# A change to a kernel

A Trainium2 kernel in raw Bass. Each change is traced through the code before it is run; then its result is given, and at the end why.

## The inputs

From the reference program:

~~~python
D_MODEL = 1024
BATCH = 1
SEQ = 256
DEPTH = 2
CTX_LEN = 256
GRID_W = 64
EPS = 1e-6
BR_WIDTH = D_MODEL // 2
N_BRANCH = 3
DA_SUB = 64
DA_VDIM = 2 * DA_SUB
DA_HEADS = BR_WIDTH // DA_VDIM
DA_QK = DA_HEADS * 2 * DA_SUB
BLOCK_Q = 128
ROPE_BASE = 10000.0
ROPE_NF = DA_SUB // 4
HY_WIDTH = BR_WIDTH
HY_SHORT = 3
HY_BANDS = 16
HY_EMB = 1 + 2 * HY_BANDS
HY_HIDDEN = 64
HY_TARGET = 1e-2
HY_FAST_DECAY = 0.3
HY_SLOW_DECAY = 1.5
HY_MIN_DECAY = math.log(HY_TARGET) / HY_SLOW_DECAY
HY_MAX_DECAY = math.log(HY_TARGET) / HY_FAST_DECAY
GM_WIDTH = BR_WIDTH
GM_GROUPS = 8
GM_CHUNK = 128
COL_K = 0
COL_V = COL_K + DA_QK
COL_Q = COL_V + BR_WIDTH
COL_GA = COL_Q + DA_QK
COL_HY = COL_GA + BR_WIDTH
COL_GB = COL_HY + 3 * HY_WIDTH
COL_GM = COL_GB + BR_WIDTH
COL_GC = COL_GM + 2 * GM_WIDTH
COL_MG = COL_GC + BR_WIDTH
COL_END = COL_MG + N_BRANCH * D_MODEL
N_HEADS = 16
HEAD_DIM = 64
ATTN_DIM = N_HEADS * HEAD_DIM
ROT_DIM = HEAD_DIM // 4
ROPE_THETA = 500000.0
D_FF = 2816
def setup_inputs(seed=0):
    out = dict(first_inputs(seed))
    for name, value in second_inputs(seed + 1).items():
        if name != "x":
            out[name + "_2"] = value
    return out
def setup_inputs(seed=0):
    import zlib
    import numpy as np
    out = dict(_drawn_inputs(seed))
    spreads = {}
    factors = {'da_lambda': 5.81,
     'da_subln': 4.72,
     'hy_short_b': 3.471,
     'gm_ln_g': 8.0,
     'gm_ln_b': 8.0,
     'gm_bs': 2.708,
     'ffn1_norm_2': 5.003,
     'mix_norm_2': 7.568,
     'ffn2_norm_2': 5.536,
     'kv_norm_2': 8.0,
     'final_norm_2': 2.722}
    for name, (base, spread) in spreads.items():
        noise = np.random.default_rng([zlib.crc32(name.encode()), seed]).standard_normal(out[name].shape)
        drawn = base * np.exp(spread * noise) if base else spread * noise
        out[name] = __import__('jax').numpy.asarray(drawn.astype(out[name].dtype))
    for name, factor in factors.items():
        out[name] = (out[name] * factor).astype(out[name].dtype)
    return out
~~~

## The kernel

This version passes the check below. Parts that the changes do not touch are left out, as marked.

~~~python
import math
from contextlib import ExitStack
import concourse.bass as bass
import numpy as np
from concourse import mybir
F32 = mybir.dt.float32
F32R = mybir.dt.float32r
ALU = mybir.AluOpType
ACT = mybir.ActivationFunctionType
AX_X = mybir.AxisListType.X
P = 128
T = 256
TT = T // P
D = 1024
KD = D // P
BR = 512
KB = BR // P
# ... lines 18 to 20 left out
HEADS_A, SUB = 4, 64
HEADS_B, HD = 16, 64
SLOT = 1024
RING = 5
AHEAD = 3
SEG = 3 * P
BLOCK = 4
UNITS = 4
# ... lines 29 to 69 left out
def build(nc, weights, x_in, ctx_in, cond_in, cols_in, consts_in, filter_consts_in, layer_in, filter_in, lam_in, tail_in, out):
# ... lines 71 to 110 left out
    with ctx:
        def sb(name, shape, dt=F32):
            return ctx.enter_context(nc.sbuf_tensor(name, shape, dt))
        def sem(name):
            return ctx.enter_context(nc.semaphore(name))
        PS = ctx.enter_context(nc.psum_tensor("PS", [P, 8, 512], F32))
        ring_at = -(-nc.sbuf_base // 32) * 32
        raw = sb("raw", [P, RING, SLOT])
        w_lo = nc.alloc_sbuf_tensor_at("w_lo", [P, RING, SLOT], F32R, offset=ring_at)
        w_hi = sb("w_hi", [P, RING, SLOT], F32R)
        x = sb("x", [P, KD, T])
        cx = sb("cx", [P, KD, T])
        h_hi = sb("h_hi", [P, KD, T], F32R)
        h_lo = sb("h_lo", [P, KD, T], F32R)
# ... lines 125 to 141 left out
        ones = sb("ones", [P, P])
        share = sb("share", [P, P])
        eps = sb("eps", [P, 1])
        c_act = cols[:, 0:KD * 32].rearrange("p (k m) -> p k m", k=KD)
        mod_raw = sb("mod_raw", [P, 48])
        ada_sums = sb("ada_sums", [P, 48])
        mod = sb("mod", [P, DEPTH, 24, 2])
# ... lines 149 to 155 stand in the diff
            return cols[:, a:a + n]
        def const(name):
            a, b = const_at[name]
            return consts[:, a:b]
# ... lines 160 to 165 left out
        def scratch(a, n):
            return arena[:, a:a + n]
# ... lines 168 to 172 left out
        branch_out = scratch(4608, 2048).rearrange("p (k t) -> p k t", k=KD)
# ... lines 174 to 218 left out
        xt = cx[:, :, :].rearrange("p (t a) c -> p t (a c)", t=TT)
        silu = scratch(0, 512).rearrange("p (t n) -> p t n", t=TT)
        act_f = scratch(512, 512).rearrange("p (f t n) -> p f t n", f=2, t=TT)
# ... lines 222 to 227 stand in the diff
        probs2 = scratch(6656, 4 * SEG).rearrange("p (b h n) -> p b h n", b=2, h=2)
        probs2_t = scratch(8192, 4 * SEG).rearrange("p (b h n) -> p b h n", b=2, h=2)
        rope_cos = scratch(9728, 256).rearrange("p (t h e) -> p t h e", t=TT, h=8)
        rope_sin = scratch(9984, 256).rearrange("p (t h e) -> p t h e", t=TT, h=8)
        unit_sq = [scratch(0, 512), scratch(512, 512), scratch(9728, 512), scratch(10240, 512)]
# ... lines 233 to 261 left out
        lam = stat[:, 76:77]
        wden = stat[:, 80:82]
        x_ss = stat[:, 56:60]
# ... lines 265 to 270 stand in the diff
        neg_lam = by_layer[:, :, 0:1]
        subln_g = by_layer[:, :, 1:2]
# ... lines 273 to 279 left out
        raw_loaded = [sem(f"raw_loaded{r}") for r in range(RING)]
        w_hi_ready = sem("w_hi_ready")
        w_lo_ready = sem("w_lo_ready")
        w_used = sem("w_used")
# ... lines 284 to 314 left out
        src_ready = sem("src_ready")
        sq_ready = sem("sq_ready")
        ms_groups = sem("ms_groups")
        ms_copied = sem("ms_copied")
        ms_ready = sem("ms_ready")
        rt_ready = sem("rt_ready")
        norm_v = sem("norm_v")
        norm_hi = sem("norm_hi")
        norm_lo = sem("norm_lo")
# ... lines 324 to 359 left out
        merge_added = sem("merge_added")
        sel_ready = sem("sel_ready")
# ... lines 362 to 367 stand in the diff
        x_ms_ready = sem("x_ms_ready")
        x_rt_ready = sem("x_rt_ready")
        rstd_units = sem("rstd_units")
        unit_turned = sem("unit_turned")
        unit_gained = sem("unit_gained")
        unit_hi = sem("unit_hi")
        unit_lo = sem("unit_lo")
# ... lines 375 to 402 left out
        def f32(ap):
            return ap.bitcast(F32)
# ... lines 405 to 420 left out
        def merged_half(p, half):
            s = slice(4 * half, 4 * half + 4)
            if p == 0:
                return g_hi[:, s, :], g_lo[:, s, :]
            if half == 1:
                return h_hi[:, s, :], h_lo[:, s, :]
            return first_hi, first_lo
# ... lines 428 to 431 left out
        def NORM_BANK(nid):
            return {0: 3, 2: 1, 4: 1}.get(nid, 2)
        def normed_of(nid_lo):
            return sq_behind if nid_lo == 0 else normed
        def squares_of(nid):
            return sq_behind if nid < 5 else sq
# ... lines 438 to 507 left out
        def _(pool):
# ... lines 509 to 513 left out
            def energy_sums(l):
# ... lines 515 to 517 left out
                nc.gpsimd.tensor_tensor(h_sq[l][:, 0, 0, :], h_sq[l][:, 0, 0, :], h_sq[l][:, 0, 1, :], ALU.add).then_inc(fil_energy, 1)
            def spectrum_pairs(l):
# ... lines 520 to 523 left out
                nc.gpsimd.tensor_tensor(spec[:, l, :, 1, :], parts[l][:, :, 0, :], parts[l][:, :, 1, :],
                                        ALU.subtract).then_inc(spec_pair, 1)
# ... lines 526 to 543 left out
            pool.wait_ge(src_ready, 16)
            pool.wait_ge(spec_ready, 1)
# ... lines 546 to 551 stand in the diff
        def _(pe):
            def mm3(dst, hi, lo, m_hi_, m_lo_, first, last, **kw):
# ... lines 554 to 556 left out
            def slot_ready(c):
                pe.wait_ge(w_lo_ready, c + 1)
            def project(c, dst, tiles=None, hi=h_hi, lo=h_lo, nk=KD, inside=None):
                slot_ready(c)
                r = c % RING
                for kk in range(nk):
                    if tiles is not None:
                        pe.wait_ge(*tiles(kk))
# ... lines 565 to 569 left out
                mm.then_inc(w_used, 1)
# ... lines 571 to 575 left out
            def pair_by_rows(c, bank, tiles):
                r = [(c + s_) % RING for s_ in range(2)]
                for kk in range(KD):
                    pe.wait_ge(*tiles(kk))
                    w = slice(kk * P, kk * P + P)
                    for s_ in range(2):
# ... lines 582 to 585 left out
                        if kk == KD - 1:
                            mm.then_inc(w_used, 1)
            def token_pair(c, bank, hi=h_hi, lo=h_lo, tiles=None, between=None):
                for half in range(2):
                    slot_ready(c + half)
                    r = (c + half) % RING
                    for t in range(TT):
                        tok = slice(t * P, t * P + P)
                        for j in range(4):
                            kk, w = 4 * half + j, slice(j * T, (j + 1) * T)
                            if tiles is not None and t == 0:
                                pe.wait_ge(*tiles(kk))
                            mm = mm3(PS[:, bank, t * T:(t + 1) * T], hi[:, kk, tok], lo[:, kk, tok], w_hi[:, r, w], w_lo[:, r, w],
                                     kk == 0 and t == 0, kk == KD - 1, skip_group_check=True)
# ... lines 600 to 615 stand in the diff
                for kk in range(KD):
                    pe.wait_ge(sq_ready, 4 * MS_ORDER.index(nid) + kk // 2 + 1)
# ... lines 618 to 621 left out
            def norm_total(nid):
                pe.wait_ge(ms_copied, MS_ORDER.index(nid) + 1)
                pe.matmul(PS[:, NORM_BANK(nid), 0:T], share[:, :], rt, start=True, stop=True).then_inc(ms_ready, 1)
# ... lines 625 to 850 left out
            def turn_merged(p, half, t):
                pe.wait_ge(merge_added, 8 * p + 4 * half + 2 + t + 1)
                for j in range(4):
                    mm = pe.transpose(PS[:, 6 + t, j * P:(j + 1) * P],
                                      merged[:, t, half, j * P:(j + 1) * P], const("ident"))
                mm.then_inc(m_turned, 1)
            def merged_sum(p, c, dst, half, first):
                r = c % RING
                hi, lo = merged_half(p, half)
# ... lines 860 to 865 left out
            def branch_sum(p, j):
# ... lines 867 to 870 left out
                if j == 0:
# ... lines 872 to 877 left out
                    pe.wait_ge(m_lo, 4 * p + 4)
                    for s_ in range(2):
                        merged_sum(p, c + s_, dst[s_], 1, False).then_inc(w_used, 1)
                else:
                    for s_ in range(2):
                        slot_ready(c + s_)
                        merged_sum(p, c + s_, dst[s_], 0, s_ == 0)
                        merged_sum(p, c + s_, dst[s_], 1, False).then_inc(w_used, 1)
# ... lines 886 to 888 left out
            def ctx_values(j, between=None):
                pe.wait_ge(src_ready, 4 * OUT_EVENT[1] + 3 + j)
                token_pair(start["ctx_v"] + 2 * j, 4 + j, g_hi, g_lo, between=between)
            def wide(c, j, t, bank, hi, lo, k0=0, nk=KD):
                r = c % RING
                tok_ = slice(t * P, t * P + P)
                for i in range(2):
                    kk, w = 2 * j + i, slice(i * BR, (i + 1) * BR)
                    mm = mm3(PS[:, bank, :], hi[:, k0 + kk, tok_], lo[:, k0 + kk, tok_], w_hi[:, r, w], w_lo[:, r, w],
                             kk == 0, kk == nk - 1)
                return mm
            def wide_slot(c, j, banks, hi=h_hi, lo=h_lo, tiles=None):
                slot_ready(c)
                if tiles is not None:
                    pe.wait_ge(*tiles(2 * j + 1))
# ... lines 904 to 926 stand in the diff
            def turn_unit(s, u, bank):
                t, h = divmod(u, 2)
                pe.wait_ge(x_units, UNITS * X_OF_SET[s] + u + 1)
                for j in range(4):
# ... lines 931 to 937 stand in the diff
                        slot_ready(c + j)
                        if j != 1:
                            pe.wait_ge(unit_lo, UNITS * s + 2 * t + j // 2 + 1)
# ... lines 941 to 948 stand in the diff
                sums(1)
                turn_unit(s, 0, turn_banks[0])
                sums(2)
# ... lines 952 to 958 stand in the diff
                    for t in range(TT):
                        o = f * T + t * P
                        mm = pe.transpose(PS[:, 2 * (b % 2), o:o + P], act_f[:, f, t, :], const("ident"))
                mm.then_inc(act_turned, 1)
            def down(n, b, c, f):
# ... lines 964 to 970 left out
                mm.then_inc(w_used, 1)
            def down_last(n, u):
# ... lines 973 to 977 left out
                for f in range(2):
# ... lines 979 to 981 left out
                    if u == UNITS - 1:
                        mm.then_inc(w_used, 1)
                if u < UNITS - 1:
                    mm.then_inc(sums_done, 1)
            def ffn_rest(n):
                c0 = start[f"ffn{n}"]
                for b in range(1, FBLOCKS):
                    c = c0 + 6 * b - 2
                    banks = (2 * (b % 2), 2 * (b % 2) + 1)
# ... lines 991 to 993 left out
                    wide_block(c, banks, 2, 4)
                    down(n, b - 1, c + 4, 0)
# ... lines 996 to 1008 stand in the diff
                    for i in range(2):
                        for t in range(TT):
# ... lines 1011 to 1041 left out
            def wo_slot(n, i, between=None, order=(0, 1)):
                c, kp, h = start[f"wo{n}"] + i, i // 2, i % 2
# ... lines 1044 to 1049 left out
            def wo_last(n, u):
                t, h = divmod(u, 2)
                c = start[f"wo{n}"] + 6 + h
                if u == 0:
                    pe.wait_ge(o2_ready, 8 * n + 8)
                if t == 0:
                    slot_ready(c)
                mm = wide(c, 3, t, u, g_hi, g_lo)
                mm.then_inc(w_used if t == 1 else sums_done, 1)
            def attention_a():
                c = start["qkv"]
                k0, q0, v0, k1, q1, v1 = range(c, c + 24, BLOCK)
# ... lines 1062 to 1115 left out
                wo_slot(0, 5)
            def keys_values():
# ... lines 1118 to 1133 stand in the diff
                pe.wait_ge(qk_ready, 10)
            def attention_b():
                qb, vb = start["q1"] + BLOCK, start["kv_late"]
# ... lines 1137 to 1227 left out
            norm_groups(5)
            ctx_values(1, lambda: norm_total(5))
# ... lines 1230 to 1261 stand in the diff
        @block.scalar
        def _(act):
            chain = [0]
            def link(ins):
                chain[0] += 1
                ins.then_inc(act_chain, 1)
                act.wait_ge(act_chain, chain[0])
            def split(c):
                if c >= TOTAL:
                    return
                r = c % RING
                act.wait_ge(raw_loaded[r], 16 * (c // RING + 1))
                nc.scalar.activation(w_hi[:, r, :], raw[:, r, :], ACT.Copy).then_inc(w_hi_ready, 1)
            def splits(c, n=2):
                for j in range(n):
                    split(c + j + AHEAD)
            def square(nid, src, event, c):
                if event is None:
                    act.wait_ge(ctx_loaded if src is cx else x_loaded, 16)
                else:
                    act.wait_ge(src_ready, 4 * event + c + 1)
                nc.scalar.activation(squares_of(nid)[:, 2 * c:2 * c + 2, :], src[:, 2 * c:2 * c + 2, :],
                                     ACT.Square).then_inc(sq_ready, 1)
# ... lines 1285 to 1287 left out
            def copy_groups(nid):
                act.wait_ge(ms_groups, MS_ORDER.index(nid) + 1)
                nc.scalar.activation(rt, PS[:, NORM_BANK(nid), 0:T], ACT.Copy).then_inc(ms_copied, 1)
            def root(nid):
                act.wait_ge(ms_ready, MS_ORDER.index(nid) + 1)
                nc.scalar.activation(rt, PS[:, NORM_BANK(nid), 0:T], ACT.Sqrt, bias=eps[:, 0:1]).then_inc(rt_ready, 1)
            def norm(nid, src, event=None):
                squares(nid, src, event)
                root(nid)
            def high(nid_lo, shift, hi=h_hi, first=0, end=KD):
                for kk in range(first, end):
                    act.wait_ge(norm_v, KD * nid_lo + kk + 1)
                    nc.scalar.activation(hi[:, kk, :], normed_of(nid_lo)[:, kk, :], ACT.Identity,
                                         bias=shift(kk)).then_inc(norm_hi, 1)
# ... lines 1302 to 1503 left out
            def high_unit(s, u):
                t, h = divmod(u, 2)
                hi, _ = parts_of(s)
                act.wait_ge(unit_gained, UNITS * s + u + 1)
                nc.scalar.activation(hi[:, 4 * h:4 * h + 4, t * P:(t + 1) * P], gained_x[:, u, :, :], ACT.Copy).then_inc(unit_hi, 1)
# ... lines 1509 to 1528 left out
            def boundary(e, s, c, rest=True):
                high_unit(s, 0)
                high_unit(s, 1)
                split(c - 1 + AHEAD)
                high_unit(s, 2)
                high_unit(s, 3)
                squares_and_root(e, c, rest)
# ... lines 1536 to 1579 left out
            def exps2(n, unit):
                b = unit % 2
                act.wait_ge(nm2_ready, 8 * n + unit + 1)
                for h in range(2):
                    m = 4 * b + h
                    nc.scalar.activation(probs2[:, b, h, 0:P], biased[:, b, h, 0:P], ACT.Exp,
                                         bias=neg_max[:, m:m + 1], accum_out=den[:, m:m + 1])
                    ins = nc.scalar.activation(probs2[:, b, h, P:SEG], biased[:, b, h, P:SEG], ACT.Exp,
                                               bias=neg_max[:, m + 2:m + 3], accum_out=den[:, m + 2:m + 3])
# ... lines 1589 to 1596 left out
            def attention_a():
                c = start["qkv"]
                k0, q0, v0, k1, q1, v1 = range(c, c + 24, BLOCK)
# ... lines 1600 to 1642 left out
                splits(wo + 4, 3)
            def keys_values():
                c = start["kv"]
# ... lines 1646 to 1660 stand in the diff
                splits(start["ffn2"], 4)
            def attention_b():
                qb, vb = start["q1"] + BLOCK, start["kv_late"]
# ... lines 1664 to 1683 left out
                for unit in range(2, 8):
# ... lines 1685 to 1687 left out
                    split(wo + unit - 2 + AHEAD)
                    heads_high(1, unit)
# ... lines 1690 to 1700 stand in the diff
            act.wait_ge(cols_loaded, 16)
            cond = col("cond", 0, KD * 32)
# ... lines 1703 to 1725 left out
            keys_queries(1, 1, branch_out, OUT_EVENT[0])
            run_pass(1)
            sums_and_norm(1, 4, 2, lambda kk: mod[:, 1, kk, 1:2], g_hi)
# ... lines 1729 to 1753 stand in the diff
                square_unit(6, 2 * t + 1)
                root_units(6, t)
        @block.vector
        def _(dve):
            V = nc.vector
            chain = [0]
            def link(ins):
                chain[0] += 1
                ins.then_inc(dve_chain, 1)
                dve.wait_ge(dve_chain, chain[0])
            def split(c):
                if c >= TOTAL:
                    return
                r = c % RING
                dve.wait_ge(w_hi_ready, c + 1)
                V.tensor_tensor(w_lo[:, r, :], raw[:, r, :], f32(w_hi[:, r, :]), ALU.subtract).then_inc(w_lo_ready, 1)
            def splits(c, n=2):
                for j in range(n):
                    split(c + j + AHEAD)
            def norm_rstd(nid):
                dve.wait_ge(rt_ready, MS_ORDER.index(nid) + 1)
                link(V.reciprocal(rstd, rt))
            def norm_split(nid_lo, src, g, shift, hi=h_hi, lo=h_lo, first=0, end=KD):
# ... lines 1777 to 1779 left out
                def low(kk):
                    dve.wait_ge(norm_hi, KD * nid_lo + kk + 1)
                    V.scalar_tensor_tensor(lo[:, kk, :], normed_of(nid_lo)[:, kk, :], shift(kk), f32(hi[:, kk, :]),
                                           ALU.add, ALU.subtract).then_inc(norm_lo, 1)
# ... lines 1784 to 1789 left out
            def post_norm_pairs(p):
                dst = sources(p)
                l, w = LAYER_OF[p], 1 if ON_CTX[p] else 0
                def take(j):
                    s = slice(2 * j, 2 * j + 2)
                    for kk in (2 * j, 2 * j + 1):
                        ins = V.scalar_tensor_tensor(branch_out[:, kk, :], branch_out[:, kk, :], gate[:, l, kk, w:w + 1], rstd,
                                                     ALU.mult, ALU.mult)
                    link(ins)
                    V.tensor_tensor(dst[:, s, :], dst[:, s, :], branch_out[:, s, :], ALU.add).then_inc(src_ready, 1)
                return take
# ... lines 1801 to 1825 left out
            def mod_gates(l):
                for w in range(2):
                    ins = V.tensor_tensor(gate[:, l, :, w], mod[:, l, 2 * KD:3 * KD, w], col(f"norm_post{l}", 0, KD), ALU.mult)
                link(ins)
            def mod_vectors(l):
                mod_part(l, ADA_TURNS, 0, 3 * KD)
                mod_gains(l)
                mod_gates(l)
            def sine_args(n):
                dve.wait_ge(fil_mm, n + 1)
                link(V.tensor_scalar(arg, PS[:, 2 + n, 0:T], col(f"filter_b{n + 1}"), col(f"freq{n}"), ALU.add, ALU.mult))
                link(V.tensor_scalar(turns, arg, 1 / (2 * math.pi), ROUND, ALU.mult, ALU.add))
                link(V.tensor_scalar(turns, turns, -ROUND, None, ALU.add))
                link(V.scalar_tensor_tensor(arg, turns, -TWO_PI_HI, arg, ALU.mult, ALU.add))
# ... lines 1840 to 1872 left out
            def spectrum_bias(l):
# ... lines 1874 to 1876 left out
                bias = conv_rt[:, l, :]
# ... lines 1878 to 1981 left out
            def run_pass(p, post=None):
# ... lines 1983 to 2063 left out
                bias = row("mix_bias").rearrange("p (k o t) -> p k o t", k=KB, o=1).to_broadcast([P, KB, TT, P])
# ... lines 2065 to 2070 left out
                def merged_low(half, t):
                    dve.wait_ge(m_hi, 4 * p + 2 * half + t + 1)
                    hi, lo = (a[:, :, t * P:(t + 1) * P] for a in merged_half(p, half))
                    V.tensor_tensor(lo, of_token(t), f32(hi), ALU.subtract).then_inc(m_lo, 1)
                for g in range(6):
# ... lines 2076 to 2090 left out
                    for t in range(TT):
# ... lines 2092 to 2100 left out
                        if b >= 1:
                            dve.wait_ge(merge_free, 12 * p + 2 * g + t + 1)
                            V.tensor_tensor(m, m, term[:, t, :], ALU.add).then_inc(merge_added, 1)
# ... lines 2104 to 2109 left out
            def take_branch_sum(p, j):
# ... lines 2111 to 2114 left out
                dve.wait_ge(w_used, c + 2)
                V.tensor_copy(branch_out[:, 2 * j:2 * j + 2, :],
                              PS[:, 4 + j % 2, :].rearrange("p (k t) -> p k t", k=2)).then_inc(src_ready, 1)
# ... lines 2118 to 2120 left out
            def sums_and_norm(p, nid, nid_lo, src, g, shift, hi=h_hi, lo=h_lo):
                for j in range(4):
                    take_branch_sum(p, j)
                    if j == 0:
# ... lines 2125 to 2145 stand in the diff
                    dve.wait_ge(sums_done, [0, 5, 8, 13][n] + u + 1)
                else:
                    dve.wait_ge(w_used, start[f"ffn{n}"] + FFN_SLOTS)
                s = slice(h * BR, (h + 1) * BR)
                V.scalar_tensor_tensor(xt[:, t, s], PS[:, 4 + u, :], 0.5, xt[:, t, s], ALU.mult, ALU.add).then_inc(x_units, 1)
            def wo_unit(n, u):
                t, h = divmod(u, 2)
                if t == 0:
                    dve.wait_ge(sums_done, [3, 11][n] + u + 1)
                else:
                    dve.wait_ge(w_used, start[f"wo{n}"] + 6 + h + 1)
                s = slice(h * BR, (h + 1) * BR)
                V.tensor_tensor(xt[:, t, s], xt[:, t, s], PS[:, u, :], ALU.add).then_inc(x_units, 1)
            def gain_unit(s, u, bank):
                h = u % 2
                dve.wait_ge(unit_turned, UNITS * s + u + 1)
                g = col(GAIN_OF_SET[s], 4 * h, 4).rearrange("p (k o) -> p k o", o=1).to_broadcast([P, 4, P])
                V.tensor_tensor(gained_x[:, u, :, :], PS[:, bank, :].rearrange("p (k t) -> p k t", k=4), g,
                                ALU.mult).then_inc(unit_gained, 1)
            def low_unit(s, u):
                t, h = divmod(u, 2)
                hi, lo = parts_of(s)
                dve.wait_ge(unit_hi, UNITS * s + u + 1)
                b = (slice(None), slice(4 * h, 4 * h + 4), slice(t * P, (t + 1) * P))
                V.tensor_tensor(lo[b], gained_x[:, u, :, :], f32(hi[b]), ALU.subtract).then_inc(unit_lo, 1)
            def mean_squares(e):
                dve.wait_ge(x_squared, UNITS * (e + 1))
# ... lines 2173 to 2186 left out
            def boundary(take, e, s, c, banks, rest=True):
# ... lines 2188 to 2202 left out
            def act_unit(n, b):
                e = [0, 2, 3, 5][n]
                for t in range(TT):
                    dve.wait_ge(silu_ready, 2 * (FBLOCKS * n + b) + t + 1)
                    gate, up = [a.rearrange("p (f n) -> p f n", f=2) for a in (silu[:, t, :], PS[:, 2 * (b % 2) + t, T:2 * T])]
# ... lines 2208 to 2279 left out
            def attention_a():
# ... lines 2281 to 2283 left out
                k0, q0, v0, k1, q1, v1 = range(c, c + 24, BLOCK)
# ... lines 2285 to 2326 left out
                splits(wo + 4)
            def keys_values():
                c = start["kv"]
# ... lines 2330 to 2349 stand in the diff
            def attention_b():
                def softmax(unit):
# ... lines 2352 to 2427 left out
            post = post_norm_pairs(0)
# ... lines 2429 to 2434 left out
            post = post_norm_pairs(1)
# ... lines 2436 to 2444 left out
            for j in range(3):
                norm_split(3, x, lambda kk: gain[:, 1, kk, 0:1], lambda kk: mod[:, 1, kk, 0:1], h_hi, h_lo, *BEHIND_SUMS[j])
            split(c + 7 + AHEAD)
# ... lines 2448 to 2472 stand in the diff
            dve.wait_ge(tail_loaded, 16)
            for t in range(TT):
                dve.wait_ge(x_squared, UNITS * 6 + 2 * t + 2)
                V.tensor_tensor(x_ms[:, t:t + 1], x_ss[:, 2 * t:2 * t + 1], x_ss[:, 2 * t + 1:2 * t + 2],
                                ALU.add).then_inc(x_ms_ready, 1)
                dve.wait_ge(x_rt_ready, 7 + t)
                link(V.reciprocal(rstd_tok[:, 6, t:t + 1], x_rt[:, t:t + 1]))
                for h in range(2):
                    s = slice(h * BR, (h + 1) * BR)
# ... lines 2482 to 2492 stand in the diff
    out = {"ident": np.eye(P)}
    def rotary(width, ang_of, cos_name, sin_name):
        cos, sin = np.ones((P, T)), np.zeros((P, T))
# ... lines 2496 to 2500 left out
    def axial(i):
        half, rest = divmod(i, 2 * nf)
        axis, fr = divmod(rest, nf)
# ... lines 2504 to 2531 left out
    lo, hi = math.log(1e-2) / 1.5, math.log(1e-2) / 0.3
# ... lines 2533 to 2539 left out
def pack(inputs):
    g = {n: np.asarray(a) for n, a in inputs.items()}
    slots = []
    def tiles(w, lo=0, hi=None):
        w = w[:, lo:hi]
        for c in range(0, w.shape[1], P):
            slots.append(w[:, c:c + P].reshape(KD, P, P).transpose(1, 0, 2).reshape(P, SLOT))
    def by_half(w):
        return w.reshape(D, -1, 2, 2, SUB // 4).transpose(0, 1, 3, 2, 4).reshape(D, -1)
    def token(w, lo=0, hi=None):
        w = w[:, lo:hi]
        for c in range(0, w.shape[1], T):
            for r in range(0, D, D // 2):
                slots.append(w[r:r + D // 2, c:c + T].reshape(4, P, T).transpose(1, 0, 2).reshape(P, SLOT))
# ... lines 2554 to 2559 stand in the diff
        else:
            for c in range(0, 3 * D, P):
# ... lines 2562 to 2572 left out
        tiles(w, 5120, 5632)
        for c in range(0, D, BR):
# ... lines 2575 to 2585 stand in the diff
            if b < FBLOCKS:
                wide(gate[:, T * b:T * (b + 1)], up[:, T * b:T * (b + 1)])
# ... lines 2588 to 2655 left out
~~~

## The check

Each version is built for the chip and then run in the instruction-level simulator with its race detector on. The run must end, and the outputs must be finite and agree with the reference within bounds. A version can fail by a data race, a semaphore race, a deadlock, NaN or inf, wrong values, a read of memory that it has not written, or a refusal by the build. The simulator fills memory that was never written with NaN and refuses most reads of bytes that still belong to an earlier tile. The race detector takes semaphore waits and drains, with what follows from them, as order. Queue order serves between TensorE's matmuls and transposes, except in the row-tile case below; on another engine it does not order a compute instruction's write after an earlier compute instruction's read, whatever the distance. It also counts as data races, when nothing orders them, two engines on one PSUM bank and 32-partition quadrant, reads included; two matmuls from different row tiles of one tiling mode into one bank and quadrant; and two Pool instructions in which different Q7 cores both read or both write the same 16 partitions, the cores being counted from each operand's start partition. A wait on an engine's compute instruction covers its earlier compute instructions. Most reads of SBUF or PSUM bytes last written under another tensor's name are refused, padding included.

## Change 1, to the kernel above

~~~diff
--- before.py
+++ after.py
@@ -149,7 +149,7 @@
         gain = sb("gain", [P, DEPTH, KD, 2])
         gate = sb("gate", [P, DEPTH, KD, 2])
         conv_rt = sb("conv_rt", [P, DEPTH, BR])
-        stat = sb("stat", [P, 88 + 14 + KB])
+        stat = sb("stat", [P, 88 + 14 + KB + 10])
         arena = sb("arena", [P, 10752])
         def col(name, j=0, n=1):
             a = col_at[name][0] + j
@@ -222,6 +222,9 @@
         act_s = scratch(5120, 512)
         act_t = scratch(5632, 512)
         act_mem = nc.dram_tensor("act_mem", (4, 32, 4, P), F32, kind="Internal").ap()
+        gate_mem = nc.dram_tensor("gate_mem", (1, D), F32, kind="Internal").ap()
+        gate_row = scratch(7680, D)
+        scaled_out = scratch(4608, 2048).rearrange("p (u n) -> p u n", u=UNITS)
         gained_x = scratch(1024, 2048).rearrange("p (u k c) -> p u k c", u=UNITS, k=4)
         tok = scratch(3072, 2048).rearrange("p (b t n) -> p b t n", b=2, t=TT)
         biased = scratch(5120, 4 * SEG).rearrange("p (b h n) -> p b h n", b=2, h=2)
@@ -265,6 +268,10 @@
         x_ms = stat[:, 60:62]
         x_rt = stat[:, 62:64]
         conv_rs = stat[:, 102:106]
+        out_ss = stat[:, 106:110]
+        out_ms = stat[:, 110:112]
+        out_rt = stat[:, 112:114]
+        out_rs = stat[:, 114:116]
         signal = stat[:, 82:84]
         rstd_tok = stat[:, 88:102].rearrange("p (e t) -> p e t", t=TT)
         by_layer = stat[:, 84:88].rearrange("p (l n) -> p l n", l=DEPTH)
@@ -362,6 +369,13 @@
         m_hi = sem("m_hi")
         m_lo = sem("m_lo")
         tail_loaded = sem("tail_loaded")
+        gate_stored = sem("gate_stored")
+        gate_loaded = sem("gate_loaded")
+        out_done = sem("out_done")
+        out_squared = sem("out_squared")
+        out_ms_ready = sem("out_ms_ready")
+        out_rt_ready = sem("out_rt_ready")
+        out_scaled = sem("out_scaled")
         x_turned = sem("x_turned")
         x_units = sem("x_units")
         x_squared = sem("x_squared")
@@ -546,6 +560,10 @@
             pool.dma_start(layer[:, :], layer_in[1]).then_inc(layer_loaded[1], 16)
             pool.wait_ge(spec_ready, 2)
             pool.wait_ge(gated_ready, 18)
+            pool.dma_start(gate_mem.rearrange("o (k p) -> p (o k)", p=P), gate[:, 1, :, 0]).then_inc(gate_stored, 16)
+            pool.wait_ge(gate_stored, 16)
+            pool.dma_start(gate_row, gate_mem.to_broadcast([P, D])).then_inc(gate_loaded, 16)
+            pool.wait_ge(gate_loaded, 16)
             pool.dma_start(layer[:, 0:ntail], tail_in).then_inc(tail_loaded, 16)
             pool.wait_ge(tail_loaded, 16)
         @block.tensor
@@ -600,16 +618,6 @@
                             if between is not None and (half, t, j) == (0, 0, 1):
                                 between()
                     mm.then_inc(w_used, 1)
-            def norm_part(nid, c):
-                pe.wait_ge(sq_ready, 4 * MS_ORDER.index(nid) + c + 1)
-                for kk in (2 * c, 2 * c + 1):
-                    mm = pe.matmul(PS[:, NORM_BANK(nid), 0:T], ones[:, :], squares_of(nid)[:, kk, :], start=(kk == 0),
-                                   stop=(kk == KD - 1))
-                if c == 3:
-                    mm.then_inc(ms_ready, 1)
-            def norm(nid):
-                for c in range(4):
-                    norm_part(nid, c)
             def norm_groups(nid):
                 if nid in (2, 4):
                     pe.wait_ge(sel_ready, 3 * nid)
@@ -904,23 +912,6 @@
                 for t in range(TT):
                     mm = wide(c, j, t, banks[t], hi, lo)
                 mm.then_inc(w_used, 1)
-            def highs_first(c, j, banks, nid_lo):
-                slot_ready(c)
-                r = c % RING
-                pe.wait_ge(norm_hi, KD * nid_lo + 2 * j + 2)
-                for t in range(TT):
-                    tok_ = slice(t * P, t * P + P)
-                    for i in range(2):
-                        kk, w = 2 * j + i, slice(i * BR, (i + 1) * BR)
-                        pe.matmul(PS[:, banks[t], :], h_hi[:, kk, tok_], w_hi[:, r, w], start=(kk == 0), stop=False)
-                        pe.matmul(PS[:, banks[t], :], h_hi[:, kk, tok_], w_lo[:, r, w], start=False, stop=False)
-                pe.wait_ge(norm_lo, KD * nid_lo + 2 * j + 2)
-                for t in range(TT):
-                    tok_ = slice(t * P, t * P + P)
-                    for i in range(2):
-                        kk, w = 2 * j + i, slice(i * BR, (i + 1) * BR)
-                        mm = pe.matmul(PS[:, banks[t], :], h_lo[:, kk, tok_], w_hi[:, r, w], start=False, stop=(kk == KD - 1))
-                mm.then_inc(w_used, 1)
             def wide_block(c, banks, first=0, end=BLOCK, hi=h_hi, lo=h_lo, tiles=None):
                 for j in range(first, end):
                     wide_slot(c + j, j, banks, hi, lo, tiles)
@@ -931,7 +922,7 @@
                     kk = 4 * h + j
                     mm = pe.transpose(PS[:, bank, j * P:(j + 1) * P], xt[:, t, kk * P:(kk + 1) * P], const("ident"))
                 mm.then_inc(unit_turned, 1)
-            def first_block(c, s, banks, behind_first):
+            def first_block(c, s, banks, behind):
                 hi, lo = parts_of(s)
                 for t in range(TT):
                     for j in range(3):
@@ -941,8 +932,8 @@
                         mm = wide(c + j, j, t, banks[t], hi, lo)
                         if t == 1:
                             mm.then_inc(w_used, 1)
-                        if t == 0 and j == 0:
-                            behind_first()
+                        if t == 0 and j < len(behind):
+                            behind[j]()
                 wide_slot(c + 3, 3, banks, hi, lo)
             def boundary(sums, s, banks, c, turn_banks):
                 sums(0)
@@ -952,7 +943,7 @@
                 turn_unit(s, 1, turn_banks[1])
                 sums(3)
                 turn_unit(s, 2, turn_banks[2])
-                first_block(c, s, banks, lambda: turn_unit(s, 3, turn_banks[3]))
+                first_block(c, s, banks, [lambda: turn_unit(s, 3, turn_banks[3])])
             def turn_act(n, b):
                 pe.wait_ge(act_ready, 2 * (FBLOCKS * n + b + 1))
                 for f in range(2):
@@ -996,13 +987,45 @@
                     if b == FBLOCKS - 1:
                         turn_act(n, b)
                     down(n, b - 1, c + 5, 1)
-            def token_units():
-                for u in range(UNITS):
-                    t, h = divmod(u, 2)
-                    pe.wait_ge(src_ready, 4 * 5 + 2 * h + 2)
-                    for j in range(4):
-                        mm = pe.transpose(PS[:, 4 + u, j * P:(j + 1) * P], x[:, 4 * h + j, t * P:(t + 1) * P], const("ident"))
-                    mm.then_inc(x_turned, 1)
+            def old_unit(u):
+                t, h = divmod(u, 2)
+                for j in range(4):
+                    mm = pe.transpose(PS[:, OLD_BANKS[u], j * P:(j + 1) * P], x[:, 4 * h + j, t * P:(t + 1) * P], const("ident"))
+                mm.then_inc(x_turned, 1)
+            def out_slot(i, t):
+                kp, h = divmod(i, 2)
+                hi, lo = merged_half(2, kp // 2)
+                if t == 0:
+                    slot_ready(start["pass2_wo"] + i)
+                mm = wide(start["pass2_wo"] + i, kp, t, SUM_BANKS[2 * t + h], hi, lo, -4 * (kp // 2))
+                if kp == 3:
+                    mm.then_inc(out_done, 1)
+                if t == 1:
+                    mm.then_inc(w_used, 1)
+            def last_sums():
+                turn_merged(2, 1, 0)
+                out_slot(0, 0)
+                out_slot(0, 1)
+                turn_merged(2, 1, 1)
+                for i in range(1, 4):
+                    out_slot(i, 0)
+                    out_slot(i, 1)
+                pe.wait_ge(src_ready, 16)
+                old_unit(0)
+                old_unit(1)
+                pe.wait_ge(m_lo, 12)
+                out_slot(4, 0)
+                out_slot(4, 1)
+                for i in range(5, 8):
+                    out_slot(i, 0)
+                out_slot(5, 1)
+                out_slot(6, 1)
+                turn_unit(0, 0, OLD_BANKS[0])
+                out_slot(7, 1)
+                turn_unit(0, 1, OLD_BANKS[1])
+                old_unit(2)
+                old_unit(3)
+                first_block(start["ffn0"], 0, (0, 1), [lambda: turn_unit(0, 2, OLD_BANKS[2]), lambda: turn_unit(0, 3, OLD_BANKS[3])])
             def turn_qk(blk, banks):
                 pe.wait_ge(tok_roped, blk + 1)
                 for half in range(2):
@@ -1118,16 +1141,16 @@
                 c = start["kv"]
                 k0, k1, v0 = range(c, c + 12, BLOCK)
                 wide_slot(k1, 0, (2, 3), kv_hi, kv_lo)
-                turn_unit(3, 0, 6)
+                turn_unit(4, 0, 6)
                 wide_slot(k1 + 1, 1, (2, 3), kv_hi, kv_lo)
                 turn_qk(4, (0, 1))
                 wide_slot(k1 + 2, 2, (2, 3), kv_hi, kv_lo)
-                turn_unit(3, 1, 7)
+                turn_unit(4, 1, 7)
                 wide_slot(k1 + 3, 3, (2, 3), kv_hi, kv_lo)
-                turn_unit(3, 2, 4)
-                pe.wait_ge(unit_gained, UNITS * 3 + 2)
+                turn_unit(4, 2, 4)
+                pe.wait_ge(unit_gained, UNITS * 4 + 2)
                 wide_slot(v0, 0, (6, 7), kv_hi, kv_lo)
-                turn_unit(3, 3, 5)
+                turn_unit(4, 3, 5)
                 wide_slot(v0 + 1, 1, (6, 7), kv_hi, kv_lo)
                 turn_qk(5, (2, 3))
                 wide_block(v0, (6, 7), 2, 4, kv_hi, kv_lo)
@@ -1230,32 +1253,22 @@
             filter_columns(1, 3)
             keys_queries(2, 3)
             run_pass(2)
-            for j in range(4):
-                branch_sum(2, j)
-                if j >= 1:
-                    norm_part(6, j - 1)
-            norm_part(6, 3)
-            c = start["ffn0"]
-            highs_first(c, 0, (0, 1), 4)
-            highs_first(c + 1, 1, (0, 1), 4)
-            token_units()
-            highs_first(c + 2, 2, (0, 1), 4)
-            highs_first(c + 3, 3, (0, 1), 4)
+            last_sums()
             ffn_rest(0)
-            boundary(lambda u: down_last(0, u), 0, (0, 1), start["qkv"], (2, 3, 4, 5))
+            boundary(lambda u: down_last(0, u), 1, (0, 1), start["qkv"], (2, 3, 4, 5))
             attention_a()
-            boundary(lambda u: wo_last(0, u), 1, (0, 1), start["ffn1"], (4, 5, 6, 7))
+            boundary(lambda u: wo_last(0, u), 2, (0, 1), start["ffn1"], (4, 5, 6, 7))
             ffn_rest(1)
-            boundary(lambda u: down_last(1, u), 2, (0, 1), start["kv"], (2, 3, 4, 5))
+            boundary(lambda u: down_last(1, u), 3, (0, 1), start["kv"], (2, 3, 4, 5))
             keys_values()
-            pe.wait_ge(unit_lo, 4 * UNITS)
+            pe.wait_ge(unit_lo, 5 * UNITS)
             wide_block(start["ffn2"], (0, 1))
             pe.wait_ge(qk_ready, 12)
             pe.wait_ge(v_ready, 3)
             ffn_rest(2)
-            boundary(lambda u: down_last(2, u), 4, (0, 1), start["q1"], (2, 3, 4, 5))
+            boundary(lambda u: down_last(2, u), 5, (0, 1), start["q1"], (2, 3, 4, 5))
             attention_b()
-            boundary(lambda u: wo_last(1, u), 5, (0, 1), start["ffn3"], (4, 5, 6, 7))
+            boundary(lambda u: wo_last(1, u), 6, (0, 1), start["ffn3"], (4, 5, 6, 7))
             ffn_rest(3)
             for n in range(UNITS):
                 down_last(3, n)
@@ -1646,15 +1659,15 @@
                 k0, k1, v0 = range(c, c + 12, BLOCK)
                 take_tok(4, k0, (0, 1), 3)
                 splits(k1, 2)
-                high_unit(3, 0)
+                high_unit(4, 0)
                 take_qk(4, k[:, 0:4, :], (0, 1))
                 split(k1 + 2 + AHEAD)
-                high_unit(3, 1)
+                high_unit(4, 1)
                 split(k1 + 3 + AHEAD)
-                high_unit(3, 2)
+                high_unit(4, 2)
                 take_tok(5, k1, (2, 3), 3)
                 split(v0 + AHEAD)
-                high_unit(3, 3)
+                high_unit(4, 3)
                 split(v0 + 1 + AHEAD)
                 take_qk(5, k[:, 4:8, :], (2, 3))
                 splits(v0 + 2, 2)
@@ -1690,11 +1703,29 @@
                     if 4 < unit + 2 < 8:
                         exps2(1, unit + 2)
                 split(wo + 6 + AHEAD)
-            def gained(nid_lo, event, gains):
-                for j in range(4):
-                    act.wait_ge(src_ready, 4 * event + j + 1)
-                    for kk in (2 * j, 2 * j + 1):
-                        nc.scalar.activation(h_hi[:, kk, :], x[:, kk, :], ACT.Copy, scale=col(gains, kk)).then_inc(norm_hi, 1)
+            def square_out(u):
+                act.wait_ge(out_done, u + 1)
+                nc.scalar.activation(unit_sq[u], PS[:, SUM_BANKS[u], :], ACT.Square, accum_out=out_ss[:, u:u + 1]).then_inc(out_squared, 1)
+            def root_out(t):
+                act.wait_ge(out_ms_ready, t + 1)
+                nc.scalar.activation(out_rt[:, t:t + 1], out_ms[:, t:t + 1], ACT.Sqrt, scale=1.0 / D, bias=eps[:, 0:1]).then_inc(out_rt_ready, 1)
+            def last_sums():
+                c = start["pass2_wo"]
+                splits(c, 4)
+                nc.scalar.activation(x_rt[:, 0:1], eps[:, 0:1], ACT.Sqrt)
+                splits(c + 4, 2)
+                square_out(0)
+                square_out(1)
+                root_out(0)
+                split(c + 6 + AHEAD)
+                square_out(2)
+                high_unit(0, 0)
+                square_out(3)
+                root_out(1)
+                high_unit(0, 1)
+                split(c + 7 + AHEAD)
+                high_unit(0, 2)
+                high_unit(0, 3)
             act.dma_start(fil, filter_in).then_inc(filter_loaded, 16)
             act.dma_start(fconsts, filter_consts_in).then_inc(filter_loaded, 16)
             act.wait_ge(ones_ready, 1)
@@ -1729,25 +1760,19 @@
             between_passes()
             keys_queries(2)
             run_pass(2)
-            for j in range(4):
-                splits(start["pass2_wo"] + 2 * j)
-                if j == 3:
-                    nc.scalar.activation(x_rt[:, 0:1], eps[:, 0:1], ACT.Sqrt)
-                square(6, branch_out, OUT_EVENT[2], j)
-            root(6)
-            gained(4, 5, "ffn10")
+            last_sums()
             squares_and_root(0, start["ffn0"])
             ffn_rest(0)
-            boundary(1, 0, start["qkv"])
+            boundary(1, 1, start["qkv"])
             attention_a()
-            boundary(2, 1, start["ffn1"])
+            boundary(2, 2, start["ffn1"])
             ffn_rest(1)
-            boundary(3, 2, start["kv"])
+            boundary(3, 3, start["kv"])
             keys_values()
             ffn_rest(2)
-            boundary(4, 4, start["q1"], False)
+            boundary(4, 5, start["q1"], False)
             attention_b()
-            boundary(5, 5, start["ffn3"])
+            boundary(5, 6, start["ffn3"])
             ffn_rest(3)
             for t in range(TT):
                 square_unit(6, 2 * t)
@@ -2125,21 +2150,48 @@
                         norm_rstd(nid)
                     if j < 3:
                         norm_split(nid_lo, src, g, shift, hi, lo, *BEHIND_SUMS[j])
-            def gained(nid_lo, gains, makes):
-                def low(j):
-                    for kk in (2 * j, 2 * j + 1):
-                        dve.wait_ge(norm_hi, KD * nid_lo + kk + 1)
-                        V.scalar_tensor_tensor(h_lo[:, kk, :], x[:, kk, :], col(gains, kk), f32(h_hi[:, kk, :]), ALU.mult,
-                                               ALU.subtract).then_inc(norm_lo, 1)
-                for j in range(4):
-                    makes(j)
-                    if j >= 1:
-                        low(j - 1)
-                low(3)
-            def token_unit(u):
+            def scale_out(u):
+                h = u % 2
+                dve.wait_ge(out_squared, u + 1)
+                V.tensor_tensor(scaled_out[:, u, :], PS[:, SUM_BANKS[u], :], gate_row[:, h * BR:(h + 1) * BR], ALU.mult).then_inc(out_scaled, 1)
+            def mean_out(t):
+                dve.wait_ge(out_squared, 2 * t + 2)
+                V.tensor_tensor(out_ms[:, t:t + 1], out_ss[:, 2 * t:2 * t + 1], out_ss[:, 2 * t + 1:2 * t + 2], ALU.add).then_inc(out_ms_ready, 1)
+            def rstd_out(t):
+                dve.wait_ge(out_rt_ready, t + 1)
+                link(V.reciprocal(out_rs[:, t:t + 1], out_rt[:, t:t + 1]))
+            def new_unit(u):
                 t, h = divmod(u, 2)
+                dve.wait_ge(out_scaled, u + 1)
                 dve.wait_ge(x_turned, u + 1)
-                V.tensor_copy(xt[:, t, h * BR:(h + 1) * BR], PS[:, 4 + u, :]).then_inc(x_units, 1)
+                V.scalar_tensor_tensor(xt[:, t, h * BR:(h + 1) * BR], scaled_out[:, u, :], out_rs[:, t:t + 1], PS[:, OLD_BANKS[u], :],
+                                       ALU.mult, ALU.add).then_inc(x_units, 1)
+            def last_sums():
+                c = start["pass2_wo"]
+                splits(c, 6)
+                dve.wait_ge(gate_loaded, 16)
+                scale_out(0)
+                mean_out(0)
+                scale_out(1)
+                rstd_out(0)
+                new_unit(0)
+                new_unit(1)
+                split(c + 6 + AHEAD)
+                gain_unit(0, 0, OLD_BANKS[0])
+                scale_out(2)
+                low_unit(0, 0)
+                gain_unit(0, 1, OLD_BANKS[1])
+                mean_out(1)
+                scale_out(3)
+                rstd_out(1)
+                low_unit(0, 1)
+                new_unit(2)
+                new_unit(3)
+                gain_unit(0, 2, OLD_BANKS[2])
+                split(c + 7 + AHEAD)
+                low_unit(0, 2)
+                gain_unit(0, 3, OLD_BANKS[3])
+                low_unit(0, 3)
             def down_unit(n, u):
                 t, h = divmod(u, 2)
                 if u < UNITS - 1:
@@ -2330,20 +2382,20 @@
                 k0, k1, v0 = range(c, c + 12, BLOCK)
                 rope(4)
                 split(k1 + AHEAD)
-                gain_unit(3, 0, 6)
+                gain_unit(4, 0, 6)
                 split(k1 + 1 + AHEAD)
-                low_unit(3, 0)
+                low_unit(4, 0)
                 split(k1 + 2 + AHEAD)
-                gain_unit(3, 1, 7)
+                gain_unit(4, 1, 7)
                 split(k1 + 3 + AHEAD)
-                low_unit(3, 1)
-                gain_unit(3, 2, 4)
+                low_unit(4, 1)
+                gain_unit(4, 2, 4)
                 rope(5)
                 split(v0 + AHEAD)
-                gain_unit(3, 3, 5)
-                low_unit(3, 2)
+                gain_unit(4, 3, 5)
+                low_unit(4, 2)
                 split(v0 + 1 + AHEAD)
-                low_unit(3, 3)
+                low_unit(4, 3)
                 splits(v0 + 2, 2)
                 take_values2(v0, (6, 7), 0, 3)
                 splits(start["ffn2"], 4)
@@ -2448,25 +2500,19 @@
             scale_short(1, 3)
             keys_queries(2)
             run_pass(2)
-            for j in range(4):
-                take_branch_sum(2, j)
-            post = post_norm_pairs(2)
-            norm_rstd(6)
-            gained(4, "ffn10", post)
-            for n in range(UNITS):
-                token_unit(n)
+            last_sums()
             rstd_between(0, start["ffn0"])
             ffn_rest(0)
-            boundary(lambda u: down_unit(0, u), 1, 0, start["qkv"], (2, 3, 4, 5))
+            boundary(lambda u: down_unit(0, u), 1, 1, start["qkv"], (2, 3, 4, 5))
             attention_a()
-            boundary(lambda u: wo_unit(0, u), 2, 1, start["ffn1"], (4, 5, 6, 7))
+            boundary(lambda u: wo_unit(0, u), 2, 2, start["ffn1"], (4, 5, 6, 7))
             ffn_rest(1)
-            boundary(lambda u: down_unit(1, u), 3, 2, start["kv"], (2, 3, 4, 5))
+            boundary(lambda u: down_unit(1, u), 3, 3, start["kv"], (2, 3, 4, 5))
             keys_values()
             ffn_rest(2)
-            boundary(lambda u: down_unit(2, u), 4, 4, start["q1"], (2, 3, 4, 5), False)
+            boundary(lambda u: down_unit(2, u), 4, 5, start["q1"], (2, 3, 4, 5), False)
             attention_b()
-            boundary(lambda u: wo_unit(1, u), 5, 5, start["ffn3"], (4, 5, 6, 7))
+            boundary(lambda u: wo_unit(1, u), 5, 6, start["ffn3"], (4, 5, 6, 7))
             ffn_rest(3)
             for n in range(UNITS):
                 down_unit(3, n)
@@ -2482,11 +2528,13 @@
                     V.scalar_tensor_tensor(final[:, t, s], xt[:, t, s], rstd_tok[:, 6, t:t + 1], tail_row("final_gain")[:, s],
                                            ALU.mult, ALU.mult).then_inc(out_ready, 1)
 OUT_EVENT = [0, 2, 4]
-X_OF_SET = [1, 2, 3, 3, 4, 5]
-GAIN_OF_SET = ["mix0", "ffn20", "kv_norm", "ffn11", "mix1", "ffn21"]
-KV_SET = 2
+X_OF_SET = [0, 1, 2, 3, 3, 4, 5]
+GAIN_OF_SET = ["ffn10", "mix0", "ffn20", "kv_norm", "ffn11", "mix1", "ffn21"]
+KV_SET = 3
+SUM_BANKS = [0, 1, 4, 5]
+OLD_BANKS = [2, 3, 6, 7]
 BEHIND_SUMS = [(0, 2), (2, 5), (5, 8)]
-MS_ORDER = [0, 2, 1, 4, 3, 5, 6]
+MS_ORDER = [0, 2, 1, 4, 3, 5]
 def constants():
     f = np.float32
     t = np.arange(T)
@@ -2554,6 +2602,10 @@
     def wide(*ws):
         for r in range(0, ws[0].shape[0], 2 * P):
             slots.append(np.concatenate([w[a:a + P] for a in (r, r + P) for w in ws], axis=1))
+    def summed(w):
+        for r in range(0, D, 2 * P):
+            for c in range(0, D, BR):
+                slots.append(np.concatenate([w[r:r + P, c:c + BR], w[r + P:r + 2 * P, c:c + BR]], axis=1))
     for l in range(DEPTH):
         if l == 0:
             token(g["ada_w"][l])
@@ -2575,11 +2627,10 @@
             for b in range(3):
                 wide(w[:, 5632 + b * D + c:5632 + b * D + c + BR])
                 wide(g["w_branch"][l, b][:, c:c + BR])
-        tiles(g["w_out"][l])
-    def summed(w):
-        for r in range(0, D, 2 * P):
-            for c in range(0, D, BR):
-                slots.append(np.concatenate([w[r:r + P, c:c + BR], w[r + P:r + 2 * P, c:c + BR]], axis=1))
+        if l == 0:
+            tiles(g["w_out"][l])
+        else:
+            summed(g["w_out"][l])
     def ffn(n, l):
         gate, up, down = (g[f"ffn{n}_w_{x}_2"][l] for x in ("gate", "up", "down"))
         for b in range(FBLOCKS + 1):
~~~

### Trace

1. Hunks in order.
- `stat` grows by 10 columns.
- New names are `gate_mem` (DRAM, 1×1024), `gate_row` (arena 7680..8704) and `scaled_out` (arena 4608..6656), plus `out_ss/out_ms/out_rt/out_rs` in `stat`.
- Seven semaphores are added.
- Pool gains two DMAs before the tail load.
- PE loses `norm_part`, `norm`, `highs_first` and `token_units`. `first_block` takes a list, and `old_unit`, `out_slot` and `last_sums` are new.
- Set numbers move up by one in boundaries and `keys_values` on three engines.
- ACT gets `square_out`, `root_out` and `last_sums`. DVE gets `scale_out`, `mean_out`, `rstd_out`, `new_unit` and `last_sums`.
- `X_OF_SET`, `GAIN_OF_SET`, `KV_SET`, `SUM_BANKS`, `OLD_BANKS` and `MS_ORDER` change.
- `pack` lays layer 1's `w_out` out with `summed`.

2. Columns of `stat`. The old width is 88+14+4 = 106, and `conv_rs` ends at 106. The new views are 106:110, 110:112, 112:114 and 114:116, against a width of 116. They are disjoint and inside. Growth is 40 bytes per partition, and the total cannot be formed.

3. Does the weight layout match `out_slot`? `summed` emits r = 0, 256, 512, 768 and c = 0, 512, so slot i has kp = i//2 and h = i%2, with rows r..r+128 in columns 0:512 and the next 128 rows in 512:1024. `wide` uses `kk = 2*j + i` and `w = slice(i*BR, (i+1)*BR)`. For i=5, kp=2: kk = 4, 5, k0 = -4, so halves are indexed 0, 1 of `merged_half(2, 1)` = `h_hi[:, 4:8]`. For i=7: kk = 6, 7 gives 2, 3. Start is at kk=0, stop at kk=7. The slot count is 8, the same as `tiles`. `summed` is now defined above the loop that calls it. The arithmetic agrees.

4. `out_done` order. Increments occur at kp=3: `out_slot(6,0)` bank 0, `out_slot(7,0)` bank 1, `out_slot(6,1)` bank 4, `out_slot(7,1)` bank 5. These are units 0, 1, 2, 3, as `square_out(u)` assumes. `w_used` is raised only at t=1, in slot order 0..7, so the ring's counts stay valid. Slots 4..7 are held together, four of five.

5. Splits. ACT does c+3..c+6, c+7, c+8, then c+9 after `root_out(0)`, and c+10 after `high_unit(0,1)`. DVE does c+3..c+8, c+9, c+10. Chunk c+8 reuses the place of c+3, released by `out_slot(3,1)`, before any new wait. Chunk c+9 needs slot 4, which precedes the `out_done` 1 that ACT already awaited. The old loop also ended at c+10, so `rstd_between` and `squares_and_root` continue from the same chunk.

6. Can the three engines block each other?
- PE reaches `out_slot(7,0)` and `out_slot(6,1)`, then `turn_unit(0,0)` needs `x_units` 1.
- DVE needs `out_squared` 1 and 2, then `out_rt_ready` 1. ACT supplies both from `out_done` 2 and `out_ms_ready` 1. `x_turned` 2 is already raised. `new_unit(0)` and `new_unit(1)` run.
- PE turns unit 0, does `out_slot(7,1)` and turns unit 1. DVE's `gain_unit(0,0)`, `scale_out(2)` (`out_done` 3 came before the turn), `low_unit(0,0)` (ACT's `high_unit(0,0)`) and `gain_unit(0,1)` follow.
- ACT waits in `root_out(1)` for `out_ms_ready` 2. DVE issues `mean_out(1)` after `gain_unit(0,1)`, which needs only `unit_turned` 2. No cycle.
- PE writes old units 2, 3, then `first_block`: t=0, j=0 needs chunk c+8 and `unit_lo` 1. `turn_unit(0,2)` needs `x_units` 3, given before `gain_unit(0,2)`. j=1 needs c+9. j=2 needs c+10 and `unit_lo` 2; DVE splits c+10 after `gain_unit(0,2)`, already turned. t=1 asks `unit_lo` 3 and 4, which DVE's last lines give. The last slot, c+11, needs slot c+6 released, done. Everything drains.

7. PSUM banks. Bank 0: ACT squares it, and DVE's `scale_out(0)` waits `out_squared` 1, so they do not meet. The next PE write to bank 0 waits `unit_lo` 1, which follows `scale_out(0)` on DVE. Bank 2: `old_unit(0)`, read by `new_unit(0)`, rewritten after `x_units` 1, read by `gain_unit(0,0)`. Banks 6 and 7 held the merged transposes; `pe.wait_ge(m_lo, 12)` precedes `old_unit(2)`, and `merged_low` itself waits `m_hi`. Banks 4 and 5 are next written by `down`, after `unit_lo` 4. That closes the new part.

8. Bank entry from the pass. `out_slot(0,0)` and `out_slot(0,1)` write banks 0 and 4 after `merge_added` 23 only; banks 1, 5, 2, 3 come after 24. Whether bank 0 is free at 23 depends on left-out lines of the merge. The half-0 lows should precede add 23 on DVE in program order, though their call lines are not printed. This stays a residual.

9. Operand overwrite in `h_hi`. Half 1 sits in `h_hi[:, 4:8]`. `high_unit(0,0)` writes 0:4. `high_unit(0,1)` writes 4:8 for token tile 0 after `turn_unit(0,1)`, which PE issues after `out_slot(7,1)`, the last reader. TensorE completes in order, so the read is done. `old_unit` reads `x` after `src_ready` 16, the end of event 3; events 4 and 5 no longer exist and no printed wait asks for more than 16.

10. Legality and hazards on DVE. `new_unit` has `scaled_out` in SBUF, `out_rs` as pointer scalar and one PSUM input; the Trainium skill's PSUM page allows one PSUM tensor. It waits `out_scaled` for its own engine's write, and `out_rs` is written through `link`. The value is old + sum·gate·rstd, with rstd from Sqrt(ss/D + eps), and gate being `gate[:, 1, :, 0]` as `post_norm_pairs(2)` used.

11. `gate_row`. The store writes element k·128+p from partition p, and the load waits `gate_stored` 16 before broadcasting; the Trainium skill's DMA page asks exactly for this completion wait. `scale_out` follows `gate_loaded` 16. The first DMA has single-element runs, 1024 of them, few enough. The load lands in arena 7680..8704 after `gated_ready` 18; which merge buffers occupy that span is not printed. `scaled_out` and `unit_sq` are written only after `out_done`, which follows `m_lo` 12, so ACT's and DVE's merge reads are finished.

12. Renumbered sets. Units run 0..6. `X_OF_SET` = 0,1,2,3,3,4,5 fits four `new_unit` increments and then each boundary. `KV_SET` 3 agrees with boundary set 3, gains "kv_norm" and "ffn11" sit at 3 and 4, and `keys_values` uses 4 on all engines. `5 * UNITS` = 20 is set 4's end. `low_unit` and `turn_unit` index by s alone.

13. Weighing: no printed line yields a fault. The riskiest new access is the `gate_row` load into the arena, ordered before its reader by `dve.wait_ge(gate_loaded, 16)` and after earlier work only by `gated_ready` 18; next is bank 0 at `merge_added` 23. If either fails, it would show as a data race. The forecast is a pass.

Verdict before the run: it passes the check (chance of passing: 74 in 100).

### Result

The version was refused by the build.

~~~text
ValueError: Your last dimension for gate_mem ap.ap=[[1, 128], [128, 8]] isn't contiguous! This results in O(n) DMAs for 1 element each. Fix or silence with `dma_start(..., allow_slow_non_contiguous=True)` or `with nc.allow_non_contiguous_dma(reason=...)`, which add [1, 1] padding
  line 2703, in kernel: build(nc, out=out, **aps)
  line 521, in build: @block.gpsimd
  line 563, in _: pool.dma_start(gate_mem.rearrange("o (k p) -> p (o k)", p=P), gate[:, 1, :, 0]).then_inc(gate_stored, 16)
~~~

## Trying a fix

The message refuses the DRAM side of the Pool store. `gate_mem.rearrange("o (k p) -> p (o k)", p=P)` walks partitions in steps of 1 and its last dimension, the 8 tiles, in steps of 128. The added line therefore moves single elements. Its source `gate[:, 1, :, 0]` has the same slip: `gate` is `[P, DEPTH, KD, 2]`, so its last dimension steps by 2. A repair needs unit steps on both sides and in the broadcast load. Storing element 8p+k achieves this in DRAM, and the permutation moves to DVE's read in `scale_out`, where a strided operand is legal. Storing `gate` with k innermost behind a view of the old index order makes the source contiguous without a copy, a semaphore or more space, and its other users keep their indices.

~~~diff
--- before.py
+++ after.py
@@ -148,5 +148,5 @@
         mod = sb("mod", [P, DEPTH, 24, 2])
         gain = sb("gain", [P, DEPTH, KD, 2])
-        gate = sb("gate", [P, DEPTH, KD, 2])
+        gate = sb("gate", [P, DEPTH, 2, KD])[:, :, :, :].rearrange("p l w k -> p l k w")
         conv_rt = sb("conv_rt", [P, DEPTH, BR])
         stat = sb("stat", [P, 88 + 14 + KB + 10])
@@ -225,4 +225,5 @@
         gate_mem = nc.dram_tensor("gate_mem", (1, D), F32, kind="Internal").ap()
         gate_row = scratch(7680, D)
+        gate_tiles = gate_row.rearrange("p (q k) -> p k q", k=KD)
         scaled_out = scratch(4608, 2048).rearrange("p (u n) -> p u n", u=UNITS)
         gained_x = scratch(1024, 2048).rearrange("p (u k c) -> p u k c", u=UNITS, k=4)
@@ -561,5 +562,5 @@
             pool.wait_ge(spec_ready, 2)
             pool.wait_ge(gated_ready, 18)
-            pool.dma_start(gate_mem.rearrange("o (k p) -> p (o k)", p=P), gate[:, 1, :, 0]).then_inc(gate_stored, 16)
+            pool.dma_start(gate_mem.rearrange("o (p k) -> p (o k)", p=P), gate[:, 1, :, 0]).then_inc(gate_stored, 16)
             pool.wait_ge(gate_stored, 16)
             pool.dma_start(gate_row, gate_mem.to_broadcast([P, D])).then_inc(gate_loaded, 16)
@@ -2154,5 +2155,7 @@
                 h = u % 2
                 dve.wait_ge(out_squared, u + 1)
-                V.tensor_tensor(scaled_out[:, u, :], PS[:, SUM_BANKS[u], :], gate_row[:, h * BR:(h + 1) * BR], ALU.mult).then_inc(out_scaled, 1)
+                V.tensor_tensor(scaled_out[:, u, :].rearrange("p (k q) -> p k q", k=4),
+                                PS[:, SUM_BANKS[u], :].rearrange("p (k q) -> p k q", k=4),
+                                gate_tiles[:, 4 * h:4 * h + 4, :], ALU.mult).then_inc(out_scaled, 1)
             def mean_out(t):
                 dve.wait_ge(out_squared, 2 * t + 2)
~~~

The store now moves eight adjacent floats per partition on both sides, and the load stays contiguous. `gate_tiles[:, 4 * h:4 * h + 4, :]` reads element 8q+k for channel 128k+q, so each product keeps its factor. Tile sizes, counts and waits are unchanged. New risk is a left-out use of `gate` that needs the tensor handle. The larger risk is a hidden race: the arena load after `gated_ready` 18, or bank 0 at `merge_added` 23. A pass remains somewhat more likely than not. Chance of passing: 62 in 100.

The patched version was refused by the build.

~~~text
AssertionError: I-8056: 2 semaphore updates (out_done, w_used) on one instruction; bass accepts 1. The compiler would reject w_used. Put w_used on a later instruction.
  line 570, in build: @block.tensor
  line 1257, in _: last_sums()
  line 1023, in last_sums: out_slot(6, 1)
  line 1005, in out_slot: mm.then_inc(w_used, 1)
~~~

### A second try, on top of the first

The first fault is gone: both DMAs now build, and the message comes from PE, where another fault of change 1 was hidden. In `out_slot`, `kp == 3` puts `out_done` on `mm` and `t == 1` puts `w_used` on the same `mm`. Slots 6 and 7 at `t = 1` meet both conditions, and one instruction accepts only one `then_inc`. The message names `out_slot(6, 1)`; `out_slot(7, 1)` would follow. Those matmuls must keep `w_used`, which frees the ring, and can signal their unit with it, as `wo_last` and `wo_unit` already do. Units 2 and 3 finish with slots 6 and 7, when `w_used` reaches `start["pass2_wo"]` + 7 and + 8, that is `start["pass2_wo"] + 5 + u`. Only `square_out` waits on `out_done`, so only its wait has to change.

~~~diff
--- before.py
+++ after.py
@@ -1000,8 +1000,8 @@
                     slot_ready(start["pass2_wo"] + i)
                 mm = wide(start["pass2_wo"] + i, kp, t, SUM_BANKS[2 * t + h], hi, lo, -4 * (kp // 2))
-                if kp == 3:
-                    mm.then_inc(out_done, 1)
                 if t == 1:
                     mm.then_inc(w_used, 1)
+                elif kp == 3:
+                    mm.then_inc(out_done, 1)
             def last_sums():
                 turn_merged(2, 1, 0)
@@ -1706,5 +1706,8 @@
                 split(wo + 6 + AHEAD)
             def square_out(u):
-                act.wait_ge(out_done, u + 1)
+                if u < 2:
+                    act.wait_ge(out_done, u + 1)
+                else:
+                    act.wait_ge(w_used, start["pass2_wo"] + 5 + u)
                 nc.scalar.activation(unit_sq[u], PS[:, SUM_BANKS[u], :], ACT.Square, accum_out=out_ss[:, u:u + 1]).then_inc(out_squared, 1)
             def root_out(t):
~~~

Each `out_slot` matmul now carries at most one update. `out_done` ends at 2 for units 0 and 1, and `w_used` still rises once per slot in order, so ACT waits for the same matmuls as before and no cycle is added. Later `w_used` increments come from the same queue. What remains is what the build hid: the arena load after `gated_ready` 18, and the entry into banks 0 and 4 without a printed `m_lo` wait for half 0. Chance of passing: 66 in 100.

The patched version passed the check.

The run confirms that the strides and the doubled updates are cured and that the left-out users of `gate` accept the view; the patched version was not run on a chip. The run tested the hunks together. ACT waits for the same matmuls, and nothing of the change is given up. "Those matmuls must keep `w_used`" is too strong: the message allows `w_used` on a later instruction, so a later PE instruction is another place. "A repair needs unit steps on both sides" in the first try is too strong as well: the message also offers an allowance, and it names only the DRAM side of the store.

## Why change 1 failed

The first rule comes from the build: in raw Bass, as here, a DMA whose last dimension is not contiguous is refused unless an allowance is given, on the call or by a `with` block around it. The Trainium skill's DMA page explains the cost, one descriptor per element. The second rule comes from the build too: one matmul takes one semaphore update. Before the change, `post_norm_pairs` read the gate in place, so no DMA carried it, and `wo_last` chose between `w_used` and `sums_done` for its matmul.

On a chip. The build refuses this version, so no program exists and nothing reaches a chip.

The trace in hindsight. Step 11 went wrong. It worked out that "The first DMA has single-element runs, 1024 of them, few enough", and so had the deciding fact, then measured it only against a descriptor limit. It assumed that a legal count makes a legal call. The view and the absence of any allowance on the call were both printed. Step 10, headed legality, looked only at DVE operands, and step 13 then said that no printed line yields a fault.

Step 4 had the second fault before it. It listed `out_done` at `out_slot(6,1)` and `out_slot(7,1)`, and `w_used` at every t=1, but did not ask whether one instruction may carry both. The first refusal hid this, and the run of the first try showed it. Step 4 also erred in a detail that did not decide the result: `out_slot(4, 1)` releases slot 4 before `out_slot(5, 0)`, so only slots 5..7 are held together. Step 12 has a slip that did not decide either: it says "Units run 0..6", but it is the sets that run 0..6, with four units each.

The worries of steps 8 and 13 about bank 0 at `merge_added` 23 and the `gate_row` load after `gated_ready` 18 did not show as races: the patched version keeps both and passed.

To carry over. When a change adds a DMA to a raw Bass kernel, write out the [step, count] list of each side: a strided last dimension, like the [128, 8] here, needs an explicit allowance on the call or around it; a descriptor count under the limit does not settle it. Where separate conditions each add a `then_inc` to one instruction, check that no call meets both.
